# A change to a kernel

A Trainium2 kernel in raw Bass. Each change is traced through the code before it is run; then its result is given, and at the end why.

## The inputs

From the reference program:

~~~python
D_MODEL = 2048
BATCH = 1
SEQ = 256
DEPTH = 2
CHUNK = 64
N_META = 16
N_MIXERS = 2
N_S5_LAYERS = (DEPTH + 1) // 2
N_ATT_LAYERS = DEPTH // 2
EPS = 1e-6
S5_WIDTH = D_MODEL // 2
S5_GROUP = 16
S5_GROUPS = S5_WIDTH // S5_GROUP
S5_STATE = 64
DT_MIN = 1e-3
DT_MAX = 1e-1
HEAD_DIM = 64
N_HEADS = D_MODEL // HEAD_DIM
N_KV = N_HEADS // 8
GQA = N_HEADS // N_KV
Q_WIDTH = N_HEADS * HEAD_DIM
KV_WIDTH = N_KV * HEAD_DIM
WINDOW = 128
WINDOW_CHUNKS = WINDOW // CHUNK
REL_BUCKETS = 32
REL_MAX_DIST = 128
D_FF = 4 * D_MODEL
kernel_name = "hybrid_s5_swa_sink_streaming_trunk"
~~~

The reference program's inputs, by name, type and shape:

~~~text
x: float32 [1, 256, 2048]
meta_tokens: float32 [16, 2048]
norm_mix_gain: float32 [2, 2048]
norm_mlp_gain: float32 [2, 2048]
s5_w_in: float32 [1, 2048, 1024]
s5_log_dt: float32 [1, 64]
s5_a_re: float32 [1, 64, 64]
s5_a_im: float32 [1, 64, 64]
s5_b_re: float32 [1, 64, 64, 16]
s5_b_im: float32 [1, 64, 64, 16]
s5_c_re: float32 [1, 64, 16, 64]
s5_c_im: float32 [1, 64, 16, 64]
s5_d: float32 [1, 1024]
s5_w_glu: float32 [1, 1024, 1024]
s5_b_glu: float32 [1, 1024]
s5_w_out: float32 [1, 1024, 2048]
attn_w_qkv: float32 [1, 2048, 2560]
attn_q_gain: float32 [1, 64]
attn_k_gain: float32 [1, 64]
attn_sinks: float32 [1, 32]
attn_w_o: float32 [1, 2048, 2048]
rel_bias_table: float32 [32, 32]
mlp_w1: float32 [2, 2048, 8192]
mlp_w2: float32 [2, 8192, 2048]
~~~

## The kernel

This version passes the check below. Parts that the changes do not touch are left out, as marked.

~~~python
import math
from contextlib import ExitStack
import numpy as np
import concourse.bass as bass
from concourse import mybir
F32, F32R, I32 = mybir.dt.float32, mybir.dt.float32r, mybir.dt.int32
ACT, ALU, AX = mybir.ActivationFunctionType, mybir.AluOpType, mybir.AxisListType
D, NMETA, SEQ = 2048, 16, 256
L = NMETA + SEQ
KT = D // 128
EPS = 1e-6
WIDTH, GROUPS, GCH, STATE = D // 2, 64, 16, 64
CT = WIDTH // 128
PAIRS = GROUPS // 2
CHUNKS = L // 2
HD, NH, NKV = 64, 32, 4
CHUNK, NC = 64, SEQ // 64
HEADS = NH // NKV
KEYS = 2 * CHUNK + NMETA
RING = 4
H_IN, H_GLU, H_OUT, H_MLP0 = 0, 16, 24, 40
H_QKV = H_MLP0 + 256
H_WO = H_QKV + 40
H_MLP1 = H_WO + 32
H_END = H_MLP1 + 256
G_IN, G_GLU, G_OUT, G_MLP0 = 0, 2, 4, 8
G_QKV = G_MLP0 + 48
G_WO = G_QKV + 5
G_MLP1 = G_WO + 4
WO_ORDER = [(g, j) for g in (0, 1) for j in range(6)] + [(g, j) for g in (0, 1) for j in (6, 7)] \
    + [(g, j) for g in (2, 3) for j in range(8)]
WO_ENDS = {WO_ORDER.index((g, 7)): g for g in range(4)}
WO_BANK = [0, 4, 0, 2]
MAGIC = 12582912.0
MAGIC12 = MAGIC / 4096
V_GAIN, V_D, V_BGLU, V_QG, V_KG, NVEC = 0, 64, 72, 80, 81, 82
REL0 = L - 1
NREL = REL0 + CHUNK
NEG = -1.0e30
# ... lines 40 to 57 left out
def trunk(nc, x, meta, g_mix, g_mlp, w_in, log_dt, a_re, a_im, b_re, b_im, c_re, c_im, d_skip,
# ... lines 59 to 62 left out
    def sem(name):
        if name not in sems:
            sems[name] = ctx.enter_context(nc.semaphore(name))
        return sems[name]
    def sb(name, shape, dt=F32):
        return ctx.enter_context(nc.sbuf_tensor(name, shape, dt))
    def at(offset, name, shape, dt=F32):
        with ExitStack() as st:
            if offset:
                st.enter_context(nc.sbuf_tensor(f"below_{name}", [128, offset // 4], F32))
            return st.enter_context(nc.sbuf_tensor(name, shape, dt))
    BY_CHUNK = [[1, 2], [2, CHUNKS]]
    BOTH = [[0, 2], [1, 4 * CHUNKS]]
    def twice(table, i):
        return view(table[:, 4 * i:4 * i + 4, :], BOTH)
    def by_pair(t):
        if not isinstance(t, bass.AP):
            t = t[:, :, :]
        return t.rearrange("p k (a c) -> p k a c", a=4)
    def view(ap, dims):
        return bass.AP(ap.tensor, ap.offset, [list(ap.ap[0])] + [list(d) for d in dims])
    with ctx:
# ... lines 85 to 95 left out
        acc = ctx.enter_context(nc.psum_tensor("acc", [128, 8, 512], F32))
# ... lines 97 to 148 left out
        qn = at(AR + 38912, "qn", [128, 4, SEQ])
        kk = at(AR + 43008, "kk", [128, NKV, 2, KEYS - 128 + CHUNK + SEQ])
# ... lines 151 to 163 left out
        vm = at(A0 + 4096, "vm", [128, NKV, HEADS, HD])
# ... lines 165 to 170 left out
        def y_of(i):
            return acc[:, 4 + i % 2, 0:L].rearrange("p (r c) -> p r c", r=2)
        out_rows = at(HG, "out_rows", [128, 2, D])
        bias_dram = nc.dram_tensor("bias_by_distance", (NH, NREL), F32, kind="Internal").ap()
        s_raw = [sem(f"raw_landed{k}") for k in range(RING)]
        block = ctx.enter_context(nc.Block())
        def half(h0, i):
            return h0 if i is None else h0 + 32 * i
        def load_half(sp, h0, i, src):
            if h0 >= RING:
                sp.wait_ge(sem("lo_split"), half(h0 - RING + 1, i))
            sp.dma_start(raw[:, h0 % RING, :, :], src).then_inc(s_raw[h0 % RING], 16)
        def split_hi(act, h0, i=None):
            k = h0 % RING
            n = 16 * (h0 // RING + 1)
            act.wait_ge(s_raw[k], n if i is None else n + 16 * (32 // RING) * i)
            if h0 >= RING:
                act.wait_ge(sem("half_used"), half(h0 - RING + 1, i))
            nc.scalar.activation(whi[:, k, :, :], raw[:, k, :, :], ACT.Copy).then_inc(sem("hi_split"), 1)
        def split_lo(dve, h0, i=None):
            k = h0 % RING
            dve.wait_ge(sem("hi_split"), half(h0 + 1, i))
            nc.vector.tensor_tensor(wlo[:, k, :, :], raw[:, k, :, :], whi[:, k, :, :],
                                    ALU.subtract).then_inc(sem("lo_split"), 1)
        def mm_half(pe, h0, i, bset, xh, xl, kt, cols, first, last, packed=False):
            pe.wait_ge(sem("lo_split"), half(h0 + 1, i))
            k, n_tok = h0 % RING, cols.stop - cols.start
            for n in range(4):
                for t in range(2):
                    for j, (w, xx) in enumerate(((whi, xh), (whi, xl), (wlo, xh))):
                        o = acc[:, bset + n // 2, SEQ * (n % 2):SEQ * (n % 2 + 1)] if packed \
                            else acc[:, 4 * bset + n, 0:n_tok]
                        m = nc.tensor.matmul(o, w[:, k, t, 128 * n:128 * n + 128], xx[:, kt + t, cols],
                                             start=first and t == 0 and j == 0 and not (packed and n % 2),
                                             stop=last and t == 1 and j == 2, skip_group_check=packed)
            m.then_inc(sem("half_used"), 1)
        ALLT, REAL = slice(0, L), slice(NMETA, L)
        def mm_group(pe, h0, i, g0, gi, xh, xl, halves, cols, ready=None):
            if g0 >= 2:
                pe.wait_ge(sem("group_out"), g0 - 1 if gi is None else g0 - 1 + 6 * gi)
            for j in range(halves):
                if ready:
                    ready(j)
                mm_half(pe, h0 + j, i, g0 % 2, xh, xl, 2 * j, cols, j == 0, j == halves - 1)
        def norm_act(act, k, g, cols, written):
            act.wait_ge(*written)
            for t in range(4 * g, 4 * g + 4):
                last = nc.scalar.activation(gained[k][0][:, t, cols], h[:, t, cols], ACT.Copy,
                                            scale=vecs[:, V_GAIN + 16 * k + t:V_GAIN + 16 * k + t + 1])
            last.then_inc(sem("hg_hi_ready"), 1)
            if 4 * k + g > 0:
                act.wait_ge(sem("ssq_ready"), 4 * k + g)
            nc.scalar.activation(sqb[:, :, cols], h[:, 4 * g:4 * g + 4, cols],
                                 ACT.Square).then_inc(sem("sq_ready"), 1)
# ... lines 225 to 237 left out
        def norm_pe(pe, k, bank, cols):
            n = cols.stop - cols.start
            for g in range(4):
                pe.wait_ge(sem("ssq_ready"), 4 * k + g + 1)
                m = nc.tensor.matmul(acc[:, bank, 0:n], ones, ssq[:, g, cols], start=g == 0, stop=g == 3)
            m.then_inc(sem("stat_ready"), 1)
        chain = [0]
        def link(ins):
            chain[0] += 1
            ins.then_inc(sem("dve_chain"), 1)
            nc.vector.wait_ge(sem("dve_chain"), chain[0])
        def newton(y, v, t):
            link(nc.vector.scalar_tensor_tensor(out=t, in0=v, scalar=-0.5, in1=y, op0=ALU.mult, op1=ALU.mult))
            link(nc.vector.tensor_tensor(t, t, y, ALU.mult))
            link(nc.vector.scalar_tensor_tensor(out=y, in0=t, scalar=1.5, in1=y, op0=ALU.add, op1=ALU.mult))
        def norm_rstd_dve(dve, k, cols):
            n = cols.stop - cols.start
            bank = STAT_BANK[k]
            dve.wait_ge(sem("stat_ready"), k + 1)
            nc.vector.tensor_scalar(var[:, cols], acc[:, bank, 0:n], 1.0 / D, EPS, ALU.mult,
                                    ALU.add).then_inc(sem("var_ready"), 1)
            dve.wait_ge(sem("rs0_ready"), k + 1)
            link(nc.vector.tensor_copy(rstd[:, cols], rs0[:, cols]))
            newton(rstd[:, cols], var[:, cols], rs0[:, cols])
        def norm_rstd_act(act, k, cols):
            act.wait_ge(sem("var_ready"), k + 1)
            nc.scalar.activation(rs0[:, cols], var[:, cols], ACT.Ln).then_inc(sem("ln_ready"), 1)
            act.wait_ge(sem("ln_ready"), k + 1)
            nc.scalar.activation(rs0[:, cols], rs0[:, cols], ACT.Exp, scale=-0.5).then_inc(sem("rs0_ready"), 1)
        STAT_BANK = [7, 4 * ((G_MLP0 + 1) % 2), 4 * ((G_QKV + 1) % 2), 4 * ((G_MLP1 + 1) % 2)]
# ... lines 268 to 272 left out
                def ready(j):
                    if c == 0 and g == 0 and j % 2 == 0:
                        pe.wait_ge(sem("hg_ready"), 4 * k + j // 2 + 1)
                    if c == 0 and g == 0 and j == 6:
                        pe.wait_ge(sem("group_out"), g0)
                        norm_pe(pe, k, STAT_BANK[k], cols)
# ... lines 279 to 282 left out
                def ready(j):
                    if g == 0 and j % 2 == 0:
                        pe.wait_ge(sem("a_ready"), 16 * layer + 2 * c + j // 2 + 1)
# ... lines 286 to 289 left out
                def ready(j):
                    if c == 0 and g == 0 and j % 2 == 0:
                        pe.wait_ge(sem("hg_ready"), 12 + j // 2 + 1)
                    if c == 0 and g == 0 and j == 6:
                        pe.wait_ge(sem("group_out"), g0)
                        norm_pe(pe, 3, STAT_BANK[3], REAL)
# ... lines 296 to 324 left out
            def a_count(m):
                return 16 * layer + 2 * c + m if i is None else 16 * layer + m + 2 * i
            def low(g):
                dve.wait_ge(sem("a_hi_ready"), a_count(g + 1))
                nc.vector.tensor_tensor(a_lo[:, 4 * g:4 * g + 4, 0:n], asq[:, :, 0:n],
                                        a_hi[:, 4 * g:4 * g + 4, 0:n], ALU.subtract).then_inc(sem("a_ready"), 1)
# ... lines 331 to 382 left out
        SIN_FULL = 6.283185
        (ARE, AIM, LDT, DT, LRE, LIM, MAG, F1, SH, SN, BRE, BIM, FRE, FIM, AR2, AI2, MAGT, FH, FL,
         T0, T1, T2, T3, T4) = range(24)
        ANGLE_PART = [slice(0, 8), slice(8, PAIRS)]
        def P(k):
            return prm[:, k, :]
        def scale_c(eng, tt, lnk, power, re, im, done):
            f = [view(prm[:, k, :], [[1, PAIRS], [0, 32]]) for k in (re, im)]
            def tile(t):
                return t.rearrange("p i (a c) -> p (i a) c", c=32)
# ... lines 393 to 403 left out
        def _(sp):
# ... lines 405 to 407 left out
            sp.wait_ge(sem("vec_landed"), 16 * 10)
            def stream(h0, w, n_groups, halves, col0=0):
                for g in range(n_groups):
                    for j in range(halves):
                        src = w[256 * j:256 * j + 256, col0 + 512 * g:col0 + 512 * g + 512]
                        load_half(sp, h0 + halves * g + j, None, src.rearrange("(t p) n -> p t n", p=128))
            def stream_mlp(H, layer):
                with sp.Fori(0, 8) as c:
                    for g in range(2):
                        for j in range(8):
                            src = w1[layer, 256 * j:256 * j + 256, bass.ds(c * 1024 + 512 * g, 512)]
                            load_half(sp, H + 8 * g + j, c, src.rearrange("(t p) n -> p t n", p=128))
                    for g in range(4):
                        for j in range(4):
                            src = w2[layer, bass.ds(c * 1024 + 256 * j, 256), 512 * g:512 * g + 512]
                            load_half(sp, H + 16 + 4 * g + j, c, src.rearrange("(t p) n -> p t n", p=128))
# ... lines 424 to 437 left out
            sp.wait_ge(sem("out_landed"), 4 * 16)
        @block.tensor
        def _(pe):
            tr = nc.tensor.transpose
            pe.wait_ge(sem("cst_landed"), 16)
            pe.wait_ge(sem("x_landed"), 48)
            for b in range(4):
                if b == 1:
                    pe.wait_ge(sem("vec_landed"), 16 * 10)
                    tr(acc[:, 6, 0:NVEC], vrow[:, :], ident[0:NVEC, 0:NVEC]).then_inc(sem("start_tr"), 1)
                    pe.wait_ge(sem("bias_in_landed"), 32)
                    nc.tensor.matmul(acc[0:NH, 7, 0:NREL], tbl[:, :], oh[:, :], start=True,
                                     stop=True).then_inc(sem("start_tr"), 1)
                    pe.wait_ge(sem("start_out"), 2)
                if b >= 2:
                    pe.wait_ge(sem("x_out"), b - 1)
                for t in range(4):
                    k, bank = 4 * b + t, 4 * (b % 2) + t
                    tr(acc[:, bank, 0:NMETA], ms[:, 128 * k:128 * k + 128], ident[0:NMETA, 0:NMETA])
                    for tb in range(2):
                        m = tr(acc[:, bank, NMETA + 128 * tb:NMETA + 128 * tb + 128],
                               xs[:, tb, 128 * k:128 * k + 128], ident)
                m.then_inc(sem("x_tr"), 1)
# ... lines 461 to 472 left out
            def c_tr(q, bank):
                for t in range(4):
                    m = tr(acc[:, bank, 128 * t:128 * t + 128], craw[:, q // 2, 4 * (q % 2) + t, :], ident)
                m.then_inc(sem("par_tr"), 1)
            c_tr(0, 7)
            def ready_in0(j):
                if j % 2 == 0:
                    pe.wait_ge(sem("hg_ready"), j // 2 + 1)
                if 2 <= j <= 4:
                    pe.wait_ge(sem("par_out"), j - 1)
                    c_tr(j - 1, 2 + j)
                if j == 6:
                    pe.wait_ge(sem("par_out"), 4)
                    norm_pe(pe, 0, STAT_BANK[0], ALLT)
# ... lines 487 to 498 left out
            def responses():
                pe.wait_ge(sem("dg_ready"), 1)
                for power in range(2):
                    for i in range(CT):
                        o = acc[:, 4 + 2 * power + i // 4, 128 * (i % 4):128 * (i % 4) + 128]
                        if power == 0:
                            nc.tensor.matmul(o, ident, dg[:, i, :], start=True, stop=False)
                        for part in range(2):
                            m = nc.tensor.matmul(o, bp[:, power, part, 128 * i:128 * i + 128], cc[:, part, i, :],
                                                 start=power == 1 and part == 0, stop=part == 1)
                m.then_inc(sem("kd_tr"), 1)
            def s5_in(i):
# ... lines 511 to 515 left out
                for part in range(2):
                    for r in range(2):
                        for a in range(4):
                            rows = slice(32 * a, 32 * a + 32)
                            m = nc.tensor.matmul(acc[:, a, CHUNKS * part:CHUNKS * (part + 1)],
                                                 wb[rows, i, 1 - r, part, :], u[rows, i, r::2],
                                                 start=part == 0 and r == 0, stop=r == 1,
                                                 skip_group_check=True)
                m.then_inc(sem("v_ready"), 1)
            def s5_out(i):
# ... lines 526 to 530 left out
                for r, power, s in ((0, 0, 0), (1, 1, 0), (1, 0, 1)):
                    nc.tensor.matmul(acc[:, bank, CHUNKS * r:CHUNKS * (r + 1)], kd[:, power, i, :],
                                     u[:, i, s::2], start=r == 0, stop=False, skip_group_check=True)
                if i == 0:
                    pe.wait_ge(sem("ca2_ready"), 1)
                pe.wait_ge(sem("zs_ready"), i + 1)
                pe.wait_ge(*((sem("zc_ready"), i + 1) if i < CT - 1 else (sem("zc_last"), 1)))
                for r in range(2):
                    for part, zz, k in ((0, zc, 0), (1, zc, 1), (1, zs, 0), (0, zs, 1)):
                        for a in range(4):
                            m = nc.tensor.matmul(
                                acc[32 * a:32 * a + 32, bank, CHUNKS * r + 1:CHUNKS * (r + 1)],
                                ca[:, r, part, i, 32 * a:32 * a + 32], zz[i % 2][:, k, CHUNKS * a:CHUNKS * (a + 1) - 1],
                                start=False, stop=zz is zs and k == 1, skip_group_check=True)
                m.then_inc(sem("y_ready"), 1)
            def glu_half(j):
                pe.wait_ge(sem("g_ready"), 2 * j + 2)
                mm_half(pe, H_GLU + j, None, G_GLU % 2, g_hi, g_lo, 2 * j, ALLT, j == 0, j == 3)
# ... lines 549 to 552 left out
                s5_out(i)
            pe.wait_ge(sem("v_read"), CT)
            glu_half(0)
            s5_out(CT - 1)
            for j in range(1, 4):
                glu_half(j)
            pe.wait_ge(sem("g_ready"), CT)
            mm_group(pe, H_GLU + 4, None, G_GLU + 1, None, g_hi, g_lo, 4, ALLT)
            for g in range(4):
                def ready(j):
                    if g == 0 and j % 2 == 0:
                        pe.wait_ge(sem("z_ready"), j // 2 + 1)
                mm_group(pe, H_OUT + 4 * g, None, G_OUT + g, None, a_hi, a_lo, 4, ALLT, ready)
            for c in range(8):
                mlp_pe(pe, H_MLP0, G_MLP0, 0, c, ALLT)
            def kv_stats():
                pe.wait_ge(sem("group_out"), G_QKV + 1)
                pe.wait_ge(sem("ksq_ready"), 1)
                pe.wait_ge(sem("v_spread"), 1)
                for t in range(2):
                    nc.tensor.matmul(acc[:, 4 + t, 0:L], block64, ksq[:, t, :], start=True, stop=True)
                    for c in range(NC):
                        tr(acc[:, 6 + t, 128 * c:128 * c + 128],
                           vpad[:, t, NMETA + CHUNK * c:NMETA + CHUNK * c + 128], ident)
                    m = tr(acc[:, 4 + t, 384:512], vmd[:, t, :, :].rearrange("p a b -> p (a b)"), ident)
                m.then_inc(sem("kv_stat"), 1)
            def q_stat(n):
                pe.wait_ge(sem("qsq_ready"), n + 1)
                if n:
                    pe.wait_ge(sem("o_out"), 2 * n)
                for pr in range(2):
                    for t in range(4):
                        m = nc.tensor.matmul(acc[:, 7, 8 * pr + 2 * t:8 * pr + 2 * t + 2],
                                             qsq[:, t, 128 * pr:128 * pr + 128], block64[:, 0::64],
                                             start=True, stop=True, skip_group_check=True)
                m.then_inc(sem("q_stat"), 1)
            def scores(s):
                n, pr = s // 2, s % 2
                if s == 0:
                    pe.wait_ge(sem("kk_landed"), 64)
                else:
                    pe.wait_ge(sem("s_read"), s)
                for t in range(4):
                    nc.tensor.matmul(acc[:, 6, 32 * t:32 * t + 32], qn[:, t, 128 * pr:128 * pr + 128],
                                     kk[:, n, :, 0:NMETA], start=True, stop=True, skip_group_check=True)
                for t in range(4):
                    for cp in range(2):
                        c = 2 * pr + cp
                        m = nc.tensor.matmul(acc[64 * cp:64 * cp + 64, 4 + t // 2, 256 * (t % 2):256 * (t % 2) + 256],
                                             qn[:, t, CHUNK * c:CHUNK * c + CHUNK],
                                             kk[:, n, :, NMETA + CHUNK * c:NMETA + CHUNK * c + 128],
                                             start=True, stop=True, skip_group_check=True)
                m.then_inc(sem("s_ready"), 1)
            def turn_probs(s):
                pe.wait_ge(sem("p_ready"), s + 1)
                pe.wait_ge(sem("p_low_ready"), s + 1)
                if s % 2 == 0:
                    pe.wait_ge(sem("s_read"), s + 2)
                if s:
                    pe.wait_ge(sem("pt_ready"), s)
                for hh in range(HEADS):
                    tr(acc[:, 2 + hh // 4, 128 * (hh % 4):128 * (hh % 4) + 128], pnw[:, hh, :], ident)
                tr(acc[:, 6, 128:256], pnm[:, :, :].rearrange("p a b -> p (a b)"),
                   ident).then_inc(sem("t_ready"), 1)
            def values(s):
                n, pr = s // 2, s % 2
                pe.wait_ge(sem("pt_ready"), s + 1)
                if s:
                    pe.wait_ge(sem("o_out"), s)
                for par in range(2):
                    rows = slice(64 * par, 64 * par + 64)
                    for cp in range(2):
                        o = acc[rows, 7, :].rearrange("p (t c q) -> p t c q", t=4, c=2)[:, :, cp, :]
                        nc.tensor.matmul(o, vw[:, 2 * pr + cp, n, :],
                                         ptw[:, par::2, CHUNK * cp:CHUNK * cp + CHUNK],
                                         start=cp == 0, stop=False, skip_group_check=True)
                    for t in range(4):
                        m = nc.tensor.matmul(acc[rows, 7, 128 * t:128 * t + 128], vm[:, n, 2 * t + par, :],
                                             ptm[:, :], start=False, stop=True, skip_group_check=True)
                m.then_inc(sem("o_made"), 1)
            def attend(n, j):
                if j == 0:
                    q_stat(n)
                    scores(2 * n)
                if j == 1:
                    scores(2 * n + 1)
                if j == 3:
                    turn_probs(2 * n)
                if j == 4:
                    values(2 * n)
                if j == 6:
                    turn_probs(2 * n + 1)
                if j == 7 and n == NKV - 1:
                    values(2 * n + 1)
            for g in range(5):
                if g == 1:
                    pe.wait_ge(sem("var_ready"), 3)
                if g >= 3:
                    values(2 * (g - 3) + 1)
                if g >= 1:
                    pe.wait_ge(sem("group_out"), G_QKV + g)
                if g == 2:
                    pe.wait_ge(sem("kv_read"), 1)
                def ready(j):
                    if g == 0 and j % 2 == 0:
                        pe.wait_ge(sem("hg_ready"), 8 + j // 2 + 1)
                    if g == 0 and j == 6:
                        pe.wait_ge(sem("group_out"), G_QKV)
                        norm_pe(pe, 2, STAT_BANK[2], ALLT)
                    if g == 1 and j == 1:
                        kv_stats()
                if g == 0:
                    mm_group(pe, H_QKV, None, G_QKV, None, hg_hi, hg_lo, 8, ALLT, ready)
                    continue
                for j in range(8):
                    ready(j)
                    mm_half(pe, H_QKV + 8 * g + j, None, 0, hg_hi, hg_lo, 2 * j, REAL, j == 0, j == 7, True)
                    if g >= 2:
                        attend(g - 2, j)
            values(5)
            for k, (g, j) in enumerate(WO_ORDER):
                if j == 0:
                    if g == 0:
# ... lines 676 to 680 left out
                if g == 0 and j % 2 == 0:
                    pe.wait_ge(sem("o_ready"), j // 2 + 1)
                mm_half(pe, H_WO + k, None, WO_BANK[g], o_hi, o_lo, 2 * j, slice(0, SEQ), j == 0, j == 7, True)
                if k < 8:
                    attend(3, k)
# ... lines 686 to 688 left out
        def _(act):
            act.dma_start(cst[:, :, :], consts.rearrange("p (a b) -> p a b", a=6)).then_inc(sem("cst_landed"), 16)
            rows = [(16 * k, (g_mix, g_mlp)[k % 2][k // 2].rearrange("(a b) -> a b", b=128)) for k in range(4)]
            rows += [(V_D, d_skip[0].rearrange("(a b) -> a b", b=128)),
                     (V_BGLU, b_glu[0].rearrange("(a b) -> a b", b=128))]
            for r0, src in rows:
                act.dma_start(vrow[r0:r0 + src.shape[0], :], src).then_inc(sem("vec_landed"), 16)
            for r0, gain in ((V_QG, q_gain), (V_KG, k_gain)):
# ... lines 697 to 705 left out
            for part, c in enumerate((c_re, c_im)):
                for dup in range(2):
                    act.dma_start(craw[:, part, :, 64 * dup:64 * dup + 64],
                                  c[0].rearrange("(i g) c p -> (g c) i p", i=CT)).then_inc(sem("c_landed"), 16)
            act.dma_start(sinkb[:, :], bass.AP(sinks.tensor, sinks.offset, [[0, 128], [1, NH]])).then_inc(sem("sink_landed"), 16)
            act.wait_ge(sem("start_out"), 2)
            act.dma_start(bias_dram, biast[:, :]).then_inc(sem("bias_stored"), 16)
# ... lines 713 to 716 left out
            def turns(src, dst_half, dst_full, ready, done):
                act.wait_ge(sem(ready), 1)
                nc.scalar.activation(dst_full, src, ACT.Sin, scale=SIN_FULL)
                nc.scalar.activation(dst_half, src, ACT.Sin, scale=SIN_FULL / 2).then_inc(sem(done), 1)
            def spread_b(power):
                act.wait_ge(sem("bc_ready"), 2 * power + 2)
                for part in range(2):
                    for g in range(2):
                        ps = slice(64 * g, 64 * g + 64)
                        op = nc.scalar.activation(
                            bp[ps, power, part, :].rearrange("p (q g c) -> p q g c", g=2, c=GCH)[:, :, g, :],
                            bc[power][ps, part, :, :], ACT.Copy)
                op.then_inc(sem("bp_ready"), 1)
# ... lines 730 to 739 left out
            def decays(i):
                if i == 0:
                    act.wait_ge(sem("half_used"), H_IN + 16)
                    act.wait_ge(sem("decay_zero"), 1)
                    act.wait_ge(sem("square_ready"), 1)
                if i >= 2:
                    act.wait_ge(sem("scan_ready"), i - 1)
                for a in range(4):
                    op = nc.scalar.activation(decay[i % 2][:, CHUNKS * a + 1:CHUNKS * (a + 1)], view(ones[:, 0:1], [[0, CHUNKS - 1]]), ACT.Copy,
                                              scale=prm[:, MAGT, 4 * i + a:4 * i + a + 1])
                op.then_inc(sem("decay_ready"), 1)
            def chunk_angles(k):
                q = ANGLE_PART[k]
                act.wait_ge(sem("angle_ready"), 1)
                nc.scalar.activation(sinb[:, q, :], cosb[:, q, :], ACT.Sin, scale=SIN_FULL)
                nc.scalar.activation(cosb[:, q, :], cosb[:, q, :], ACT.Sin, scale=SIN_FULL / 2).then_inc(sem("angle_sines"), 1)
                act.wait_ge(sem("angle_sines"), k + 1)
                nc.scalar.activation(cosb[:, q, :], cosb[:, q, :], ACT.Square).then_inc(sem("half_sq"), 1)
# ... lines 758 to 763 left out
            for i in range(CT):
# ... lines 765 to 770 left out
                act.wait_ge(sem("gh_ready"), i + 1)
                nc.scalar.activation(view(g_hi[:, i, :], BY_CHUNK), ghb, ACT.Copy, scale=0.5).then_inc(sem("g_hi_ready"), 1)
            for j in range(8):
                split_hi(act, H_GLU + j + RING)
# ... lines 775 to 791 left out
            bd = bias_dram
            for par in range(2):
                act.dma_start(bias_w[64 * par:64 * par + 64, :, :],
                              bass.AP(bd.tensor, REL0 - 2 * CHUNK + 1, [[1, 64], [NREL, NH], [1, 128]])).then_inc(sem("bias_landed"), 16)
            for pr in range(2):
                for par in range(2):
                    first = REL0 - NMETA - CHUNK * (2 * pr + par + 1) + 1
                    act.dma_start(bias_m[64 * par:64 * par + 64, pr, :, :],
                                  bass.AP(bd.tensor, first, [[1, 64], [NREL, NH], [1, NMETA]])).then_inc(sem("bias_landed"), 16)
            mlp_act(act, H_MLP0, G_MLP0, 0, 0, None, ALLT, False)
            with act.Fori(1, 7) as c:
                mlp_act(act, H_MLP0, G_MLP0, 0, None, c, ALLT, False)
            mlp_act(act, H_MLP0, G_MLP0, 0, 7, None, ALLT, True)
            def inverse_root(v, y, ready, n, done):
                act.wait_ge(sem(ready), n)
                nc.scalar.activation(y, v, ACT.Ln).then_inc(sem(done + "_ln"), 1)
                act.wait_ge(sem(done + "_ln"), n)
                nc.scalar.activation(y, y, ACT.Exp, scale=-0.5).then_inc(sem(done), 1)
            def q_squares(n):
                act.wait_ge(sem("group_out"), G_QKV + 2 + n)
                nc.scalar.activation(qsq[:, :, :], qn[:, :, :], ACT.Square).then_inc(sem("qsq_ready"), 1)
            def exps(s):
                e, p = e_sb[s % 2], s_sb[s % 2]
                b = 6 * (s % 2)
                act.wait_ge(sem("max_ready"), s + 1)
                if s >= 2:
                    act.wait_ge(sem("p_ready"), s - 1)
                    act.wait_ge(sem("p_low_ready"), s - 1)
                for hh in range(HEADS):
                    nc.scalar.activation(e[:, hh, :], p[:, hh, :], ACT.Exp, bias=small[:, b + 1, hh:hh + 1],
                                         accum_out=small[:, b + 3, hh:hh + 1])
                nc.scalar.activation(small[:, b + 4, :], small[:, b + 2, :], ACT.Exp).then_inc(sem("exp_ready"), 1)
            def turned(s):
                act.wait_ge(sem("t_ready"), s + 1)
                nc.scalar.activation(ptw[:, :, :].rearrange("p h (c q) -> p (h c) q", q=CHUNK)[:, :, ::-1],
                                     acc[:, 2:4, :].rearrange("p b (t q) -> p (b t) q", q=CHUNK), ACT.Copy)
                nc.scalar.activation(ptm[:, :].rearrange("p (c q) -> p c q", q=CHUNK)[:, :, ::-1],
                                     acc[:, 6, 128:256].rearrange("p (c q) -> p c q", q=CHUNK),
                                     ACT.Copy).then_inc(sem("pt_ready"), 1)
            def out_rows(s):
                n, pr = s // 2, s % 2
                act.wait_ge(sem("o_made"), s + 1)
                nc.scalar.activation(o_sb[:, 4 * n:4 * n + 4, 128 * pr:128 * pr + 128],
                                     acc[:, 7, :].rearrange("p (t q) -> p t q", t=4), ACT.Copy).then_inc(sem("o_out"), 1)
            def out_hi(n):
                act.wait_ge(sem("o_out"), 2 * n + 2)
                if n == 0:
                    act.wait_ge(sem("half_used"), H_WO)
                nc.scalar.activation(o_hi[:, 4 * n:4 * n + 4, :], o_sb[:, 4 * n:4 * n + 4, :],
                                     ACT.Copy).then_inc(sem("o_hi_ready"), 1)
            def attend(n, j):
                if j == 1:
                    exps(2 * n)
                if j == 3:
                    turned(2 * n)
                if j == 4:
                    exps(2 * n + 1)
                if j == 5:
                    out_rows(2 * n)
                if j == 6:
                    turned(2 * n + 1)
# ... lines 853 to 887 left out
        def _(pool):
            pchain = [0]
            def plink(ins):
                pchain[0] += 1
                ins.then_inc(sem("pool_chain"), 1)
                pool.wait_ge(sem("pool_chain"), pchain[0])
# ... lines 894 to 935 left out
            for n in range(NKV):
                p = n % 2
                pool.dma_start(kk[64 * (1 - p):64 * (1 - p) + 64, n, 1 - p, :],
                               kk[64 * p:64 * p + 64, n, p, :]).then_inc(sem("kk_landed"), 16)
            for s in range(8):
                b = 6 * (s % 2)
# ... lines 942 to 949 left out
        def _(dve):
            v = nc.vector
            tt, ts, stt = v.tensor_tensor, v.tensor_scalar, v.scalar_tensor_tensor
            def x_out(b):
                dve.wait_ge(sem("x_tr"), b + 1)
                v.tensor_copy(h[:, 4 * b:4 * b + 4, :], acc[:, 4 * (b % 2):4 * (b % 2) + 4, 0:L]).then_inc(sem("x_out"), 1)
# ... lines 956 to 962 left out
            v.tensor_copy(prow[:, 2, :].rearrange("q (g p) -> q g p", g=2),
                          view(dtrow[:, :], [[1, 2], [0, STATE]])).then_inc(sem("dt_spread"), 1)
            x_out(2)
            dve.wait_ge(sem("start_out"), 2)
# ... lines 967 to 1004 left out
            def to_nearest(dst, src, magic=MAGIC):
                link(ts(dst, src, magic, magic, ALU.add, ALU.subtract))
            def params_1():
                exp_exact(P(DT), P(LDT))
                tt(P(LRE), P(ARE), P(DT), ALU.mult)
                link(tt(P(LIM), P(AIM), P(DT), ALU.mult))
                link(ts(P(F1), P(LIM), 1 / (2 * math.pi), None, ALU.mult))
                to_nearest(P(T0), P(F1))
                tt(P(F1), P(F1), P(T0), ALU.subtract).then_inc(sem("turn_ready"), 1)
# ... lines 1014 to 1033 left out
            def params_3():
# ... lines 1035 to 1045 left out
                wide = [[1, PAIRS], [0, 25]]
                n_ = view(steps, [[0, PAIRS], [1, 25]])
                link(tt(angs[:, :, :], view(P(FH), wide), n_, ALU.mult))
                to_nearest(angr[:, :, :], angs[:, :, :])
                link(tt(angs[:, :, :], angs[:, :, :], angr[:, :, :], ALU.subtract))
                link(tt(angr[:, :, :], view(P(FL), wide), n_, ALU.mult))
                link(tt(angs[:, :, :], angs[:, :, :], angr[:, :, :], ALU.add))
            def angles(k):
                flat = cosb[:, :, :].rearrange("p q j -> p (q j)")
                if k == 0:
                    link(tt(cosb[:, :, :].rearrange("p q (a b) -> p q a b", b=8),
                            view(angs[:, :, :], [[25, PAIRS], [1, 17], [0, 8]]),
                            view(angs[:, :, 17:18], [[25, PAIRS], [0, 17], [1, 8]]), ALU.add))
                elif k == 1:
                    dve.wait_ge(sem("bp_ready"), 2)
                    link(ts(rnd[:, :], flat, MAGIC, MAGIC, ALU.add, ALU.subtract))
                else:
                    tt(flat, flat, rnd[:, :], ALU.subtract).then_inc(sem("angle_ready"), 1)
# ... lines 1064 to 1086 left out
            for g in range(2):
                tt(u[:, 4 * g:4 * g + 4, :], acc[:, 4 * g:4 * g + 4, 0:L], view(rstd[:, :], [[0, 4], [1, L]]),
                   ALU.mult).then_inc(sem("group_out"), 1)
            for k in range(4):
# ... lines 1091 to 1093 left out
            def cosines(k):
                dve.wait_ge(sem("half_sq"), k + 1)
                c = cosb[:, ANGLE_PART[k], :].rearrange("p q j -> p (q j)")
                ts(c, c, -2.0, 1.0, ALU.mult, ALU.add).then_inc(sem("angle_ready"), 1)
                dve.wait_ge(sem("angle_ready"), k + 2)
            cosines(0)
            def responses_out():
                dve.wait_ge(sem("kd_tr"), 1)
                dve.wait_ge(sem("ca2_ready"), 1)
                tt(kd[:, :, :, :].rearrange("p r i n -> p (r i) n"),
                   acc[:, 4:8, :].rearrange("p b (t n) -> p (b t) n", t=4),
                   view(mask32, [[0, 16], [1, 128]]), ALU.mult).then_inc(sem("kd_ready"), 1)
            def rotate_in(i):
                zz = z[i % 2]
                vin = view(acc[:, 0:4, 0:2 * CHUNKS], [[CHUNKS, 2], [512, 4], [1, CHUNKS]])
                dve.wait_ge(sem("v_ready"), i + 1)
                if i:
                    dve.wait_ge(sem("scan_ready"), i)
                tt(by_pair(rot), vin, by_pair(twice(cosb, i)), ALU.mult)
                if i >= 2:
                    dve.wait_ge(sem("zc_ready"), i - 1)
                    dve.wait_ge(sem("zs_ready"), i - 1)
                tt(by_pair(zz), vin, by_pair(twice(sinb, i)), ALU.mult).then_inc(sem("v_read"), 1)
            def scan(i):
                zz = z[i % 2]
                dve.wait_ge(sem("v_read"), i + 1)
                tt(rot[:, 0, :], rot[:, 0, :], zz[:, 1, :], ALU.add)
                link(tt(rot[:, 1, :], rot[:, 1, :], zz[:, 0, :], ALU.subtract))
                dve.wait_ge(sem("decay_ready"), i + 1)
                for part in range(2):
                    op = v.tensor_tensor_scan(out=zz[:, part, :], data0=decay[i % 2][:, :], data1=rot[:, part, :],
                                              initial=0.0, op0=ALU.mult, op1=ALU.add)
                op.then_inc(sem("scan_ready"), 1)
            def rotate_out(i):
                zz, o = z[i % 2], zs[i % 2]
                sine = sinb[:, 4 * i:4 * i + 4, :].rearrange("p a c -> p (a c)")
                dve.wait_ge(sem("scan_ready"), i + 1)
                if i >= 2:
                    dve.wait_ge(sem("y_ready"), i - 1)
                tt(o[:, 0, :], zz[:, 0, :], sine, ALU.mult)
                stt(out=o[:, 1, :], in0=zz[:, 1, :], scalar=-1.0, in1=sine, op0=ALU.mult,
                    op1=ALU.mult).then_inc(sem("zs_ready"), 1)
                if i == CT - 1:
                    tt(zc[i % 2][:, :, :], zz[:, :, :], twice(cosb, i),
                       ALU.mult).then_inc(sem("zc_last"), 1)
            def s5_cubic(i):
                dve.wait_ge(sem("ysq_ready"), i + 1)
                stt(out=tb[:, :, :], in0=tb[:, :, :], scalar=1.0, in1=y_of(i), op0=ALU.add,
                    op1=ALU.mult).then_inc(sem("t_made"), 1)
            def s5_gelu(i):
                dve.wait_ge(sem("th_ready"), i + 1)
                stt(out=ghb, in0=thb[:, :, :], scalar=1.0, in1=y_of(i), op0=ALU.add, op1=ALU.mult).then_inc(sem("gh_ready"), 1)
            def s5_low(i):
                dve.wait_ge(sem("g_hi_ready"), i + 1)
                stt(out=view(g_lo[:, i, :], BY_CHUNK), in0=ghb, scalar=0.5, in1=view(g_hi[:, i, :], BY_CHUNK),
                    op0=ALU.mult, op1=ALU.subtract).then_inc(sem("g_ready"), 1)
            for s in range(CT + 2):
# ... lines 1151 to 1169 left out
                split_lo(dve, H_GLU + j + RING)
                if j % 4 == 3:
                    g = j // 4
                    if g:
                        dve.wait_ge(sem("z_ready"), 1)
                    dve.wait_ge(sem("g_ready"), CT)
                    link(tt(asq[:, :, :], g_hi[:, 4 * g:4 * g + 4, :], g_lo[:, 4 * g:4 * g + 4, :], ALU.add))
                    dve.wait_ge(sem("glu_tanh"), g + 1)
                    stt(out=rbuf[:, :, :], in0=rbuf[:, :, :], scalar=1.0, in1=asq[:, :, :],
                        op0=ALU.add, op1=ALU.mult).then_inc(sem("group_out"), 1)
                    dve.wait_ge(sem("z_hi_ready"), g + 1)
                    stt(out=a_lo[:, 4 * g:4 * g + 4, :], in0=rbuf[:, :, :], scalar=0.5,
                        in1=a_hi[:, 4 * g:4 * g + 4, :], op0=ALU.mult, op1=ALU.subtract).then_inc(sem("z_ready"), 1)
            def residual(G, g, cols):
                n = cols.stop - cols.start
                dst = h[:, 4 * g:4 * g + 4, cols]
                tt(dst, dst, acc[:, 4 * ((G + g) % 2):4 * ((G + g) % 2) + 4, 0:n], ALU.add).then_inc(sem("group_out"), 1)
            for j in range(16):
                if j % 4 == 3:
                    dve.wait_ge(sem("half_used"), H_OUT + j + 1)
                    residual(G_OUT, j // 4, ALLT)
                split_lo(dve, H_OUT + j + RING)
                if j % 4 == 3:
                    norm_dve(dve, 1, j // 4, ALLT)
            mlp_dve(dve, H_MLP0, G_MLP0, 0, 0, None, ALLT, False)
            with dve.Fori(1, 7) as c:
                mlp_dve(dve, H_MLP0, G_MLP0, 0, None, c, ALLT, False)
            mlp_dve(dve, H_MLP0, G_MLP0, 0, 7, None, ALLT, True)
            def q_root(n):
                dve.wait_ge(sem("q_stat"), n + 1)
                var_q, root, t = small[:, 14:16, :], small[:, 12:14, :], small[:, 16:18, :]
                ts(var_q, acc[:, 7, 0:16].rearrange("p (c h) -> p c h", c=2), EPS, None,
                   ALU.add).then_inc(sem("qv_ready"), 1)
                dve.wait_ge(sem("qv_ready"), n + 1)
                link(ts(t.bitcast(I32), var_q.bitcast(I32), 1, None, ALU.logical_shift_right))
                link(ts(root.bitcast(I32), t.bitcast(I32), -1.0, float(0x5F3759DF), ALU.mult, ALU.add))
                for _ in range(4):
                    newton(root, var_q, t)
            def softmax_max(s):
                n, pr, b = s // 2, s % 2, 6 * (s % 2)
                p = s_sb[s % 2]
                dve.wait_ge(sem("s_ready"), s + 1)
                if s >= 2:
                    dve.wait_ge(sem("exp_ready"), s - 1)
                root = small[:, 12 + pr, :]
                tt(p[:, :, 0:128], acc[:, 4:6, :].rearrange("p b (t k) -> p (b t) k", k=128),
                   view(root, [[1, HEADS], [0, 128]]), ALU.mult)
                tt(p[:, :, 128:KEYS], acc[:, 6, 0:128].rearrange("p (h k) -> p h k", k=NMETA),
                   view(root, [[1, HEADS], [0, NMETA]]), ALU.mult).then_inc(sem("s_read"), 1)
                dve.wait_ge(sem("s_read"), s + 1)
                tt(p[:, :, 0:128], p[:, :, 0:128], bias_w[:, 8 * n:8 * n + 8, :], ALU.add)
                link(tt(p[:, :, 128:KEYS], p[:, :, 128:KEYS], bias_m[:, pr, 8 * n:8 * n + 8, :], ALU.add))
                if pr == 0:
                    link(v.memset(p[0:64, :, 0:CHUNK], NEG))
                link(v.tensor_reduce(out=small[:, b, :], in_=p[:, :, :], axis=AX.X, op=ALU.max))
                sk = sinkb[:, 8 * n:8 * n + 8]
                link(tt(small[:, b, :], small[:, b, :], sk, ALU.max))
                link(ts(small[:, b + 1, :], small[:, b, :], -1.0, None, ALU.mult))
                tt(small[:, b + 2, :], sk, small[:, b + 1, :], ALU.add).then_inc(sem("max_ready"), 1)
            def softmax_den(s):
                b = 6 * (s % 2)
                dve.wait_ge(sem("exp_ready"), s + 1)
                link(tt(small[:, b + 3, :], small[:, b + 3, :], small[:, b + 4, :], ALU.add))
                v.reciprocal(small[:, b + 5, :], small[:, b + 3, :]).then_inc(sem("rden_ready"), 1)
                dve.wait_ge(sem("rden_ready"), s + 1)
                if s:
                    dve.wait_ge(sem("t_ready"), s)
                tt(pnw[:, 0:4, :], e_sb[s % 2][:, 0:4, 0:128], view(small[:, b + 5, 0:4], [[1, 4], [0, 128]]),
                   ALU.mult).then_inc(sem("p_low_ready"), 1)
            def out_low(n):
                dve.wait_ge(sem("o_hi_ready"), n + 1)
                rows = (slice(None), slice(4 * n, 4 * n + 4))
                tt(o_lo[rows], o_sb[rows], o_hi[rows], ALU.subtract).then_inc(sem("o_ready"), 1)
            def attend(n, j):
                if j == 0:
                    if n == 0:
                        dve.wait_ge(sem("bias_landed"), 96)
                        dve.wait_ge(sem("sink_landed"), 16)
                    q_root(n)
                    softmax_max(2 * n)
                if j == 1:
                    softmax_den(2 * n)
                    softmax_max(2 * n + 1)
                if j == 4:
                    softmax_den(2 * n + 1)
            for j in range(40):
                g = j // 8
                if j == 6:
                    norm_rstd_dve(dve, 2, ALLT)
                if j % 8 == 7:
                    dve.wait_ge(sem("half_used"), H_QKV + j + 1)
                    b = 4 * ((G_QKV + g) % 2)
                    if g == 0:
                        tt(kvb[:, :, :], acc[:, b:b + 4, 0:L], view(rstd[:, :], [[0, 4], [1, L]]),
                           ALU.mult).then_inc(sem("group_out"), 1)
                        dve.wait_ge(sem("group_out"), G_QKV + 1)
                        dve.wait_ge(sem("kv_zero"), 1)
                        v.tensor_copy(vpad[:, :, 0:NMETA], kvb[:, 2:4, 0:NMETA])
                        v.tensor_copy(vpad[:, :, NMETA + CHUNK:], kvb[:, 2:4, NMETA:])
                        v.tensor_copy(vmd[:, :, :, :], view(kvb[:, 2:4, 0:NMETA], [[L, 2], [0, HEADS], [1, NMETA]])
                                      ).then_inc(sem("v_spread"), 1)
                    else:
                        if g > 1:
                            dve.wait_ge(sem("s_ready"), 2 * g - 2)
                        tt(qn[:, :, :].rearrange("p t (c q) -> p (t c) q", q=CHUNK)[:, :, ::-1],
                           acc[:, 0:2, :].rearrange("p b (c q) -> p (b c) q", q=CHUNK),
                           view(rstd[:, REAL], [[0, 4], [1, SEQ]]), ALU.mult).then_inc(sem("group_out"), 1)
                    if g == 4:
                        out_low(0)
                split_lo(dve, H_QKV + j + RING)
                if j == 9:
# ... lines 1281 to 1284 left out
                    for t in range(2):
                        op = tt(vm[:, 2 * t:2 * t + 2, :, :], view(acc[:, 4 + t, 384:512], [[HD, 2], [0, HEADS], [1, HD]]),
                                view(mask8, [[0, 2], [1, HEADS], [0, HD]]), ALU.mult)
                    op.then_inc(sem("kv_read"), 1)
                if j == 10:
                    dve.wait_ge(sem("k_root"), 1)
                    newton(ky[:, :, :], kv_[:, :, :], ksq[:, :, :])
                    for n in range(NKV):
                        ps = slice(64 * (n % 2), 64 * (n % 2) + 64)
                        for dst, src in ((slice(0, NMETA), slice(0, NMETA)), (slice(NMETA + CHUNK, None), slice(NMETA, L))):
                            op = stt(out=kk[ps, n, n % 2, dst], in0=kvb[ps, n // 2, src], scalar=vecs[ps, V_KG:V_KG + 1],
                                     in1=ky[ps, n // 2, src], op0=ALU.mult, op1=ALU.mult)
                    op.then_inc(sem("kk_half"), 1)
# ... lines 1298 to 1316 left out
            with dve.Fori(1, 7) as c:
                mlp_dve(dve, H_MLP1, G_MLP1, 1, None, c, REAL, False)
            mlp_dve(dve, H_MLP1, G_MLP1, 1, 7, None, REAL, True)
_INS = ["x", "meta_tokens", "norm_mix_gain", "norm_mlp_gain", "s5_w_in", "s5_log_dt", "s5_a_re", "s5_a_im",
        "s5_b_re", "s5_b_im", "s5_c_re", "s5_c_im", "s5_d", "s5_w_glu", "s5_b_glu", "s5_w_out", "attn_w_qkv",
        "attn_q_gain", "attn_k_gain", "attn_sinks", "attn_w_o", "rel_bias_table", "mlp_w1", "mlp_w2"]
def kernel(**inputs):
# ... lines 1324 to 1328 left out
    for name, a in [(n, inputs[n]) for n in _INS] + [("consts", consts), ("onehot", onehot)]:
        a = np.ascontiguousarray(a)
        arrays[f"in_{name}"] = a
        args.append(nc.dram_tensor(f"in_{name}", a.shape, mybir.dt.from_np(a.dtype), kind="ExternalInput").ap())
    args.append(nc.dram_tensor("out", (1, SEQ, D), F32, kind="ExternalOutput").ap())
# ... lines 1334 to 1337 left out
~~~

## The check

Each version is built for the chip and then run in the instruction-level simulator with its race detector on. The run must end, and the outputs must be finite and agree with the reference within bounds. A version can fail by a data race, a semaphore race, a deadlock, NaN or inf, wrong values, a read of memory that it has not written, or a refusal by the build. The simulator fills memory that was never written with NaN and refuses most reads of bytes that still belong to an earlier tile.

## Change 1, to the kernel above

~~~diff
--- before.py
+++ after.py
@@ -596,12 +596,14 @@
                     nc.tensor.matmul(acc[:, 6, 32 * t:32 * t + 32], qn[:, t, 128 * pr:128 * pr + 128],
                                      kk[:, n, :, 0:NMETA], start=True, stop=True, skip_group_check=True)
                 for t in range(4):
-                    for cp in range(2):
-                        c = 2 * pr + cp
-                        m = nc.tensor.matmul(acc[64 * cp:64 * cp + 64, 4 + t // 2, 256 * (t % 2):256 * (t % 2) + 256],
-                                             qn[:, t, CHUNK * c:CHUNK * c + CHUNK],
-                                             kk[:, n, :, NMETA + CHUNK * c:NMETA + CHUNK * c + 128],
-                                             start=True, stop=True, skip_group_check=True)
+                    for par in range(2):
+                        rows = slice(64 * par, 64 * par + 64)
+                        for cp in range(2):
+                            c = 2 * pr + cp
+                            m = nc.tensor.matmul(acc[64 * cp:64 * cp + 64, 4 + par, 128 * t:128 * t + 128],
+                                                 qn[rows, t, CHUNK * c:CHUNK * c + CHUNK],
+                                                 kk[rows, n, par, NMETA + CHUNK * c:NMETA + CHUNK * c + 128],
+                                                 start=True, stop=True, skip_group_check=True)
                 m.then_inc(sem("s_ready"), 1)
             def turn_probs(s):
                 pe.wait_ge(sem("p_ready"), s + 1)
@@ -619,15 +621,16 @@
                 pe.wait_ge(sem("pt_ready"), s + 1)
                 if s:
                     pe.wait_ge(sem("o_out"), s)
-                for par in range(2):
-                    rows = slice(64 * par, 64 * par + 64)
-                    for cp in range(2):
-                        o = acc[rows, 7, :].rearrange("p (t c q) -> p t c q", t=4, c=2)[:, :, cp, :]
+                halves = [slice(64 * par, 64 * par + 64) for par in range(2)]
+                for cp in range(2):
+                    for par in range(2):
+                        o = acc[halves[par], 7, :].rearrange("p (t c q) -> p t c q", t=4, c=2)[:, :, cp, :]
                         nc.tensor.matmul(o, vw[:, 2 * pr + cp, n, :],
                                          ptw[:, par::2, CHUNK * cp:CHUNK * cp + CHUNK],
                                          start=cp == 0, stop=False, skip_group_check=True)
-                    for t in range(4):
-                        m = nc.tensor.matmul(acc[rows, 7, 128 * t:128 * t + 128], vm[:, n, 2 * t + par, :],
+                for t in range(4):
+                    for par in range(2):
+                        m = nc.tensor.matmul(acc[halves[par], 7, 128 * t:128 * t + 128], vm[:, n, 2 * t + par, :],
                                              ptm[:, :], start=False, stop=True, skip_group_check=True)
                 m.then_inc(sem("o_made"), 1)
             def attend(n, j):
@@ -1212,8 +1215,9 @@
                 if s >= 2:
                     dve.wait_ge(sem("exp_ready"), s - 1)
                 root = small[:, 12 + pr, :]
-                tt(p[:, :, 0:128], acc[:, 4:6, :].rearrange("p b (t k) -> p (b t) k", k=128),
-                   view(root, [[1, HEADS], [0, 128]]), ALU.mult)
+                tt(p[:, :, 0:128].rearrange("p (t b) k -> p b t k", b=2),
+                   acc[:, 4:6, :].rearrange("p b (t k) -> p b t k", k=128),
+                   view(root, [[1, 2], [2, 4], [0, 128]]), ALU.mult)
                 tt(p[:, :, 128:KEYS], acc[:, 6, 0:128].rearrange("p (h k) -> p h k", k=NMETA),
                    view(root, [[1, HEADS], [0, NMETA]]), ALU.mult).then_inc(sem("s_read"), 1)
                 dve.wait_ge(sem("s_read"), s + 1)
~~~

### Trace

1. The diff, hunk by hunk.
   - Hunk 1, `scores`: the window-score matmul with K=128 and N=256 becomes two with K=64 and N=128, one per `par`. Output moves from bank `4 + t // 2`, columns `256 * (t % 2)`, to bank `4 + par`, columns `128 * t`. Operands become `qn[rows, t, ...]` and `kk[rows, n, par, ...]`. `s_ready` is still incremented once.
   - Hunk 2, `values`: the same matmuls into bank 7, with `cp` now outside `par` and `t` outside `par`. The local name `halves` replaces `rows`. `o_made` is unchanged.
   - Hunk 3, `softmax_max`: the DVE multiply reads banks 4 and 5 as (b, t, k), writes `p` through `(t b) k -> p b t k`, and reads `root` through `[[1, 2], [2, 4], [0, 128]]`.

2. Does halving K lose part of the product? The DVE fills `kk[ps, n, n % 2, dst]` with `ps = 64 * (n % 2)`. The pool DMA copies `kk[64 * p.., n, p, :]` to `kk[64 * (1 - p).., n, 1 - p, :]`. For n=0 the DVE fills rows 0..63 of plane 0 and the DMA fills rows 64..127 of plane 1. For n=1 the DVE fills rows 64..127 of plane 1 and the DMA fills rows 0..63 of plane 0. Both diagonal blocks therefore hold the same key head for every n. The old K=128 product gave separate heads in its two 128-column halves, which requires the off-diagonal blocks to be zero; the code that zeroes them is not among the printed lines. The passing version computes per-head scores, and `q_stat` treats the two 64-row halves as separate heads through `block64[:, 0::64]`. Plane `par` restricted to rows `par` is thus the same product with its zero terms dropped.

3. Bounds. `kk` has `KEYS - 128 + CHUNK + SEQ` = 144-128+64+256 = 336 columns. For c=0 the slice is 16..143, for c=2 it is 144..271, and for c=3 it is 208..335. The last column read is 335, inside the row. Every byte read was also read by the old slice, so no unwritten byte is newly touched. The stationary operand is [64, 64], the moving one [64, 128] and the output [64, 128], with both inputs starting at partition 0 or 64.

4. Is the tile position legal? Row start is 64*par and column start is 64*cp, both in {0, 64}. The Trainium skill's TensorE page takes the row position from the operands' start and the column position from the output's start, at 0/32/64/96, and lets row and column tiling compose. The kernel already uses row slices in `s5_in` (`rows = slice(32 * a, 32 * a + 32)`) and 64-partition outputs in `scores`. The output needs 128 fp32 columns, 128*3+128 = 512 at the end, which is exactly one bank.

5. Can two row tiles write one bank at once? For t=0 the order is (par0, cp0, bank 4), (par0, cp1, bank 4), (par1, cp0, bank 5), (par1, cp1, bank 5). For t=1 it returns to row tile 0 with bank 4, and t=3 ends with row tile 64 on bank 5. Bank 4 sees only row tile 0 and bank 5 only row tile 64. The skill's PSUM page makes different row tiles on one bank the hazard and permits different column tiles there. The preceding meta matmuls, with K=128, go to bank 6. `4 + par` keeps the row tiles apart.

6. Earlier users of banks 4 and 5. For s=1 to 7, `pe.wait_ge(sem("s_read"), s)` precedes the writes, so the DVE has read step s-1, which also means those matmuls had landed. For s=0, `kv_stats` wrote banks 4..7, and `pe.wait_ge(sem("kv_read"), 1)` at g==2 comes before `attend(0, 0)`. The Q projections use bset 0, packed, which is banks 0 and 1. The WO group g=1 uses bank 4 onward from k=6, after `scores(7)` at k=1. Its surrounding waits at 676 to 680 are partly left out, but the two-bank footprint of the window scores in `scores` is the same.

7. Does one increment on the last matmul cover the row tiles? `m` is t=3, par=1, cp=1. The TensorE page states that matmuls start and complete in program order, row tiles included, and calls a single increment on the last one sound. `s_ready` reaches s+1 exactly once per step.

8. `start=True` on each matmul. In bank 4, quadrants 0 and 1, t=1 clears the bits left by t=0 but not its data. No later matmul accumulates onto t=0's columns, so its values stay readable. All four t slices are complete overwrites.

9. Head order in the DVE read. Old: head 4*(t//2) + 2*(t%2) + par = 2t+par. New source index (b, t) is bank 4+b, columns 128t, which is head 2t+b. Destination `(t b)` with b=2 gives head 2t+b. `root` offset is b + 2t. First (0,0) is head 0; middle (1,1) is head 3; last (1,3) is 1+6 = 7. `q_stat` writes column `8 * pr + 2 * t` plus 0 or 1, the same order. The bias add and the meta columns index by plain head and still match.

10. Legality of that multiply. All three views are (2, 4, 128) past the partition. Three free dimensions with a PSUM input already appear in `rotate_in` through `by_pair`, and in the `vm` multiply. One input is in PSUM and one in SBUF, output fp32 to SBUF. The destination steps are 288 for t, 144 for b and 1 for k; largest element 7*144+127, inside each head's 144. The bytes match the old write, so `exp_ready` s-1 still covers the reuse, and the `s_read` increment is still on the following multiply.

11. `values`, new order: (cp0, par0, start), (cp0, par1, start), (cp1, par0), (cp1, par1), then t0..t3 with par0 then par1. Does par1's start wipe par0's bits before par0 accumulates? It writes partitions 64..127, quadrants 2 and 3; par0 is in quadrants 0 and 1. The PSUM page measures the zero region as the bank times the quadrants written and says groups in different quadrants are independent. So par0's cp0 columns keep set bits. At cp1, par0's columns are clear and are overwritten with bits set. The t matmul over 128t..128t+127 then adds on both c halves. This interleaving is new and depends on the quadrant rule.

12. Bank 7 collisions in `values`: `vw[...]`, `ptw`, `vm` and `ptm` are used with all 128 rows, so there is one full-height row tile and two column tiles on disjoint partitions, which is permitted. The last matmul is t=3, par=1, and `o_made` follows all sixteen sums in program order. The `pt_ready` and `o_out` waits are kept.

13. Names. `halves` is local to `values`; the `halves` of `mm_group` is a parameter elsewhere. The comprehension is built before use, and `rows` is no longer used in `values`. No wait was removed.

14. Weighing. No fault was found. The riskiest new access is par1's `start` in bank 7 while par0's sum is open, closed by `acc[halves[par], 7, :]` placing it in other quadrants. Next is the row tiling in `scores`, closed by `4 + par`. The forecast is that the version passes.

Verdict before the run: it passes the check (chance of passing: 90 in 100).

### Result

The version passed the check. It also gave the right result on a Trainium2 chip.

## Why change 1 passed

A near version failed with a data race:

~~~text
PsumBankConflict: PSUM bank conflict (core 0): PE WRITE(acc) and the earlier PE WRITE(acc) both use PSUM bank 5, partitions 0-31, and nothing orders them: the earlier instruction is PE instruction #8132 and engine PE is only synchronized with PE instructions through #8093. PSUM collision: two Tensor Engine matmuls from different row tiles (stationary operands at SBUF partitions 64 and 0, tiling mode 64x64) write the same PSUM bank quadrant (partitions 0-63 and 0-63) without ordering. The PE array runs different row tiles of one tiling mode concurrently; on trn2 this is NRT error 1004 (PSUM_COLLISION) at 4 or more fp32 columns per matmul and silently wrong sums at 1-2 columns.
[cut]
~~~

From that version to this one:

~~~diff
--- before.py
+++ after.py
@@ -596,10 +596,10 @@
                     nc.tensor.matmul(acc[:, 6, 32 * t:32 * t + 32], qn[:, t, 128 * pr:128 * pr + 128],
                                      kk[:, n, :, 0:NMETA], start=True, stop=True, skip_group_check=True)
-                for t0, t1 in ((0, 2), (2, 0), (1, 3), (3, 1)):
-                    for par, t in ((0, t0), (1, t1)):
+                for t in range(4):
+                    for par in range(2):
                         rows = slice(64 * par, 64 * par + 64)
                         for cp in range(2):
-                            c, col = 2 * pr + cp, 256 * (t % 2) + 128 * par
-                            m = nc.tensor.matmul(acc[64 * cp:64 * cp + 64, 4 + t // 2, col:col + 128],
+                            c = 2 * pr + cp
+                            m = nc.tensor.matmul(acc[64 * cp:64 * cp + 64, 4 + par, 128 * t:128 * t + 128],
                                                  qn[rows, t, CHUNK * c:CHUNK * c + CHUNK],
                                                  kk[rows, n, par, NMETA + CHUNK * c:NMETA + CHUNK * c + 128],
@@ -1216,6 +1216,7 @@
                     dve.wait_ge(sem("exp_ready"), s - 1)
                 root = small[:, 12 + pr, :]
-                tt(p[:, :, 0:128], acc[:, 4:6, :].rearrange("p b (t k) -> p (b t) k", k=128),
-                   view(root, [[1, HEADS], [0, 128]]), ALU.mult)
+                tt(p[:, :, 0:128].rearrange("p (t b) k -> p b t k", b=2),
+                   acc[:, 4:6, :].rearrange("p b (t k) -> p b t k", k=128),
+                   view(root, [[1, 2], [2, 4], [0, 128]]), ALU.mult)
                 tt(p[:, :, 128:KEYS], acc[:, 6, 0:128].rearrange("p (h k) -> p h k", k=NMETA),
                    view(root, [[1, HEADS], [0, NMETA]]), ALU.mult).then_inc(sem("s_read"), 1)
~~~

The likeliest break is in `scores`. K drops from 128 to 64, so stationary operands start at SBUF partition 0 or 64 and form two row tiles that the PE array can run concurrently. Both the message and the Trainium skill's PSUM page forbid unordered writes by different row tiles to one bank quadrant. `acc[64 * cp:64 * cp + 64, 4 + par, 128 * t:128 * t + 128]` keeps row tile 0 in bank 4 and row tile 64 in bank 5. The two `cp` outputs sharing a bank are column tiles on disjoint partitions, which is allowed.

The near version chose `4 + t // 2`. Its first trip, (0, 2), sends par 0 to bank 4 and par 1 to bank 5. Its second, (2, 0), sends par 0 to bank 5, which par 1 has just written, with no wait between. The message reports bank 5, stationary partitions 64 and 0, and partitions 0-63 for both writes. The likely pair is the `cp` = 0 matmuls of those trips. Alternating banks inside a pair did not separate successive pairs.

The new layout puts head 2t+b in bank 4+b at column 128t. The DVE multiply follows it with `"p (t b) k -> p b t k"` and `[[1, 2], [2, 4], [0, 128]]`. Across steps, `pe.wait_ge(sem("s_read"), s)` guards reuse of the banks.

The trace in hindsight. The forecast was right. Step 5 decided it, by following each row tile to its own bank, and step 9 confirmed that the DVE reads heads 0 to 7 in matching order. In step 12, `values` issues 4 + 8 = 12 matmuls, which complete sixteen blocks of sums: 2 halves, 4 t and 2 chunks.

Step 2 leaned on unprinted zeroing of the off-diagonal `kk` blocks, and step 6 on partly unprinted waits before the output projection. The simulator pass settles both for the check, and the chip's right result agrees. The open groups in bank 7 of step 11 gave right values in both runs, as the measured quadrant rule on the PSUM page predicts.

To carry over. When a matmul's contraction is split into row tiles, list bank and row tile for each matmul in issue order, across successive pairs as well as within one, and check that no bank quadrant receives unordered writes from two row tiles. Then check that the reader's access pattern follows the new bank layout.
